# Three residual layers: attention, gated recurrence, and state-space with windowed attention

A Trainium2 kernel in Tile, and a series of changes to it. Each change is traced through the code, then its result is given.

The kernel keeps the residual stream of 256 tokens in eight resident tiles `self.x` and applies an attention mixer, a recurrent mixer and a combined state-space and windowed-attention mixer, each followed by a feed-forward stage. The weights in `WEIGHTS` arrive by DMA on the sync queue into four `wr` buffers, and `split_w` divides each piece marked `split` into a high part `wh` on ScalarE and a remainder `wl` on VectorE for float32r matmuls, most of whose `pg` results in PSUM `evac` sums into `slot` tiles. Norm statistics are squares from ScalarE, summed over partitions by a ones-matmul in `stat_rs`, and the inverse root `rs` is applied later through `rsb`. Generators driven by `spawn`, `tick` and `finish` interleave tasks such as `ada_task` with the main stream. Semaphores are derived from tile accesses, and a tile owns a buffer of its tag from its first write until its last access.

## The inputs

The reference program's inputs, by name, type and shape:

~~~text
x: float32 [1, 256, 2048]
norm_mix: float32 [2, 2048]
norm_ffn: float32 [2, 2048]
attn_w_qkv: float32 [1, 2048, 3072]
attn_q_gain: float32 [1, 128]
attn_k_gain: float32 [1, 128]
attn_w_o: float32 [1, 2048, 2048]
rnn_w_in: float32 [1, 2048, 4096]
rnn_conv_w: float32 [1, 4, 2048]
rnn_conv_b: float32 [1, 2048]
rnn_w_a: float32 [1, 2, 8, 256, 256]
rnn_b_a: float32 [1, 2, 2048]
rnn_w_i: float32 [1, 2, 8, 256, 256]
rnn_b_i: float32 [1, 2, 2048]
rnn_lambda: float32 [1, 2, 2048]
rnn_w_out: float32 [1, 2048, 2048]
ffn_w_gate: float32 [2, 2048, 5632]
ffn_w_up: float32 [2, 2048, 5632]
ffn_w_down: float32 [2, 5632, 2048]
c_2: float32 [1, 2048]
w_ada_2: float32 [1, 2048, 12288]
b_ada_2: float32 [1, 12288]
g_pre_mix_2: float32 [1, 2048]
g_post_mix_2: float32 [1, 2048]
w_in_2: float32 [1, 2048, 2304]
attn_sinks_2: float32 [1, 16]
lam_re_2: float32 [1, 64, 64]
lam_im_2: float32 [1, 64, 64]
log_step_2: float32 [1, 64]
ssm_b_re_2: float32 [1, 64, 64, 16]
ssm_b_im_2: float32 [1, 64, 64, 16]
ssm_c_re_2: float32 [1, 64, 16, 64]
ssm_c_im_2: float32 [1, 64, 16, 64]
ssm_d_2: float32 [1, 64, 16]
w_glu_2: float32 [1, 1024, 1024]
g_attn_out_2: float32 [1, 1024]
g_ssm_out_2: float32 [1, 1024]
w_out_2: float32 [1, 2048, 2048]
g_pre_ffn_2: float32 [1, 2048]
g_post_ffn_2: float32 [1, 2048]
w_up_2: float32 [1, 2048, 11264]
conv_w_2: float32 [1, 3, 11264]
conv_b_2: float32 [1, 11264]
w_down_2: float32 [1, 5632, 2048]
~~~

## The kernel

This version passes the check below. Parts that the changes do not touch are left out, as marked.

~~~python
from contextlib import ExitStack
import numpy as np
import concourse.bass as bass
import concourse.tile as tile
from concourse import mybir
F32 = mybir.dt.float32
F32R = mybir.dt.float32r
AF = mybir.ActivationFunctionType
ALU = mybir.AluOpType
AX = mybir.AxisListType
PSUM = bass.MemoryType.PSUM
DRAM = bass.MemoryType.DRAM
T = 256
D = 2048
DFF = 5632
EPS = 1e-6
NKT = 4
MUL, ADD, SUB, MAX, BYP = ALU.mult, ALU.add, ALU.subtract, ALU.max, ALU.bypass
VEC = [
    ("norm_mix0", 16), ("norm_mix1", 16), ("norm_ffn0", 16), ("norm_ffn1", 16),
    ("q_gain", 1), ("k_gain", 1),
    ("conv_w", 64), ("conv_b", 16), ("b_a", 32), ("b_i", 32), ("lam", 32),
    ("b_ada", 96), ("g_pre_mix", 16), ("g_post_mix", 16), ("g_pre_ffn", 16), ("g_post_ffn", 16),
    ("c", 16), ("g_attn", 8), ("g_ssm", 8), ("ssm_d", 8),
    ("conv_w2", 264), ("conv_b2", 88),
    ("lam_re", 32), ("lam_im", 32), ("log_step", 32), ("sinks", 16),
]
VOFF = {}
# ... lines 29 to 32 left out
NVEC = _o
WEIGHTS = ["wqkv", "wo", "wg0", "wu0", "wd0", "wrin", "wgt", "wrout", "wg1", "wu1", "wd1",
           "win2", "wout2", "wglu", "wup2", "wdn2"]
def ktiles(k0, k1):
    n = k1 - k0
    cnt = -(-n // NKT)
    out, a = [], k0
    for i in range(cnt):
        b = k0 + (n * (i + 1) + cnt - 1) // cnt
        out.append((a, b))
        a = b
    return out
class Build:
    def __init__(self, ctx, tc, A, stop=None):
        self.tc, self.nc, self.A, self.stop = tc, tc.nc, A, stop
        e = ctx.enter_context
        self.cp = e(tc.tile_pool(name="cp", bufs=1))
        self.wp = e(tc.tile_pool(name="wp", bufs=3))
        self.sp = e(tc.tile_pool(name="sp", bufs=1))
        self.pg = e(tc.tile_pool(name="pg", bufs=2, space=PSUM))
        self.pa = e(tc.tile_pool(name="pa", bufs=4, space=PSUM))
        self.dp = e(tc.tile_pool(name="dp", bufs=1, space=DRAM))
        self.tasks = []
    def slot(self, name, shape=(128, 2, 256), dtype=F32):
        return self.sp.tile(list(shape), dtype, tag="s", name=name, bufs=56)
    def half(self, name, shape=(128, 1, 256), dtype=F32):
        return self.sp.tile(list(shape), dtype, tag="h", name=name, bufs=14)
    def small(self, name, n):
        return self.sp.tile([128, n], F32, tag=f"m{n}", name=name, bufs=8)
    def const(self, name, shape, dtype=F32):
        return self.cp.tile(list(shape), dtype, tag=name, name=name, bufs=1)
    def bank(self, name="pa"):
        return self.pa.tile([128, 512], F32, tag="pa", name=name)
    def vec(self, name, i=0, n=None):
        o, w = VOFF[name]
        return self.vecs[:, o + i:o + (w if n is None else i + n)]
    def tt(self, out, a, b, op, eng=None):
        (eng or self.nc.vector).tensor_tensor(out=out, in0=a, in1=b, op=op)
    def ts(self, out, a, s1, op0, s2=None, op1=None, eng=None):
        if op1 is None:
            (eng or self.nc.vector).tensor_scalar(out=out, in0=a, scalar1=s1, scalar2=None, op0=op0)
        else:
            (eng or self.nc.vector).tensor_scalar(out=out, in0=a, scalar1=s1, scalar2=s2, op0=op0, op1=op1)
    def stt(self, out, a, s, b, op0, op1):
        self.nc.vector.scalar_tensor_tensor(out=out, in0=a, scalar=s, in1=b, op0=op0, op1=op1)
    def act(self, out, in_, func, **kw):
        self.nc.scalar.activation(out=out, in_=in_, func=func, **kw)
    def mm(self, out, lhsT, rhs, start=True, stop=True, **kw):
        self.nc.tensor.matmul(out, lhsT, rhs, start=start, stop=stop, **kw)
    def spawn(self, g, now=True):
        if now:
            try:
                next(g)
            except StopIteration:
                return g
        self.tasks.append(g)
        return g
    def tick(self):
        for g in list(self.tasks):
            try:
                next(g)
            except StopIteration:
                if g in self.tasks:
                    self.tasks.remove(g)
    def finish(self, *gs):
        for g in gs:
            for _ in g:
                pass
            if g in self.tasks:
                self.tasks.remove(g)
    LOAD_AHEAD, SPLIT_AHEAD = 4, 2
    def plan_weights(self):
        A = self.A
        S = []
        def add(key, aps, k0, k1, split=True):
            seq = []
            for (a, b) in ktiles(k0, k1):
                for bi, ap in enumerate(aps):
                    S.append((ap[:, a:b, :], b - a, split))
                    seq.append((bi, a, b))
            self.plan.append((key, len(aps), seq))
        def out_gemm(key, w, k0, k1):
            add((key, 0), [w[0], w[1]], k0, k1)
            for j in range(2, 8):
                add((key, j), [w[j]], k0, k1)
        def ffn(l):
            for h in range(2):
                for b in range(11 * h, 11 * h + 11):
                    add(("g", l, b), [A[f"wg{l}"][b]], 0, 16)
                    add(("u", l, b), [A[f"wu{l}"][b]], 0, 16)
                out_gemm(("d", l, h), A[f"wd{l}"], 22 * h, 22 * h + 22)
# ... lines 124 to 155 left out
    def load_w(self):
        ap, n, split = self.S[self.n_load]
        t = self.wp.tile([128, NKT, 256], F32, tag="wr", name="wr", bufs=4)
        self.nc.sync.dma_start(out=t[:, :n, :], in_=ap)
        self.wt[self.n_load] = t
        self.n_load += 1
    def split_w(self):
        i = self.n_split
        ap, n, split = self.S[i]
        self.n_split += 1
        if not split:
            return
        wr = self.wt[i]
        wh = self.wp.tile([128, NKT, 256], F32R, tag="wh", name="wh")
        wl = self.wp.tile([128, NKT, 256], F32R, tag="wl", name="wl")
        self.nc.scalar.copy(out=wh[:, :n, :], in_=wr[:, :n, :])
        self.tt(wl[:, :n, :], wr[:, :n, :], wh[:, :n, :].bitcast(F32), SUB)
        self.wt[i] = (wh, wl)
    def next_w(self):
        i = self.n_use
        while self.n_load < min(len(self.S), i + self.LOAD_AHEAD):
            self.load_w()
        while self.n_split < min(len(self.S), i + 1 + self.SPLIT_AHEAD):
            while self.n_load <= self.n_split:
                self.load_w()
            self.split_w()
        self.n_use += 1
        return self.wt.pop(i)
    def gemm(self, key, xs, kbase=0):
# ... lines 185 to 187 left out
        ps = [self.pg.tile([128, 2, 512], F32, tag="pg", name="pg") for _ in range(nb)]
# ... lines 189 to 201 left out
    def evac(self, ps, name="ev"):
        t = self.slot(name)
        self.nc.scalar.copy(out=t, in_=ps[:, :, 256:512])
        self.tt(t, ps[:, :, 0:256], t, ADD)
        return t
    def split_to(self, out, src, g=None, srcs=None):
        hi, lo = out[:, 0, :], out[:, 1, :]
        if g is None:
            self.nc.scalar.copy(out=hi, in_=src)
            self.tt(lo, src, hi.bitcast(F32), SUB)
        else:
            self.act(hi, src, AF.Copy, scale=g)
            self.stt(lo, src, g, hi.bitcast(F32), MUL, SUB)
    def stat(self, n):
        return {"acc": None, "n": n}
    def stat_add(self, s, x):
        sq = self.slot("sq")
        self.act(sq, x, AF.Square)
        if s["acc"] is None:
            s["acc"] = sq
        else:
            self.tt(s["acc"], s["acc"], sq, ADD, eng=self.nc.gpsimd)
    def stat_rs(self, s, perm=False, keep_v=False):
        ps = self.bank("psn")
        acc = s["acc"]
        self.mm(ps[:, 0:256], self.ones, acc[:, 0, :], start=True, stop=False)
        self.mm(ps[:, 0:256], self.ones, acc[:, 1, :], start=False, stop=True)
        v = self.half("v")
        w = self.half("w")
        src = ps[:, 0:256]
        if perm:
            self.ts(v.rearrange("p a (k i) -> p (a i) k", i=4),
                    src.rearrange("p (i k) -> p i k", i=4), 1.0 / s["n"], MUL, EPS, ADD)
        else:
            self.ts(v[:, 0, :], src, 1.0 / s["n"], MUL, EPS, ADD)
        rs = self.half("rs")
        if keep_v:
            self.nc.vector.tensor_copy(out=w, in_=v)
            v, w = w, v
            self.rsqrt(w, rs)
        else:
            self.rsqrt(v, rs)
        s["v"], s["rs"] = v, rs
    def rsqrt(self, v, y):
        self.act(y, v, AF.Ln)
        self.act(y, y, AF.Exp, scale=-0.5)
        self.tt(v, v, y, MUL)
        self.tt(v, v, y, MUL)
        self.ts(v, v, -0.5, MUL, 1.5, ADD)
        self.tt(y, y, v, MUL)
        return y
    def rsb(self, s):
        return s["rs"].to_broadcast([128, 2, 256])
    def new_xc(self):
        return [self.slot(f"xc{k}", dtype=F32R) for k in range(16)]
    def split_x(self, j, g, xc):
        for m in range(2):
            k = 2 * j + m
            xc[k] = self.slot("xc", dtype=F32R)
            self.split_to(xc[k], self.x[j][:, m, :], self.vec(g, k, 1))
    def add_x(self, j, ps):
        self.tt(self.x[j], self.x[j], ps[:, :, 0:256], ADD)
        self.tt(self.x[j], self.x[j], ps[:, :, 256:512], ADD)
    def proj_x(self, key, xs, kbase=0, st=None, g=None, xc=None):
        def one(j, ps):
            self.add_x(j, ps)
            if st is None:
                return
            self.stat_add(st, self.x[j])
            if g is not None:
                self.split_x(j, g, xc)
            yield
        for j in [0] + list(range(2, 8)):
            ps = self.gemm((key, j), xs, kbase)
            for i, p in enumerate(ps):
                self.spawn(one(j + i, p))
    def stat_task(self, st, **kw):
        def run():
            yield
            yield
            self.stat_rs(st, **kw)
        return run()
    def setup(self):
        nc, A = self.nc, self.A
        self.x = [self.const(f"x{j}", [128, 2, 256]) for j in range(8)]
        self.vecs = self.const("vecs", [128, NVEC])
        self.ct = self.const("ct", [128, 1152])
        self.ones = self.const("ones", [128, 128])
        nc.sync.dma_start(out=self.vecs, in_=A["vecs"])
        for j in range(8):
            nc.sync.dma_start(out=self.x[j], in_=A["x"][j])
        nc.vector.memset(self.ones, 1.0)
        self.xpad = [self.const(f"xpad{i}", [128, 2, 260]) for i in range(4)]
        for t in self.xpad:
            nc.gpsimd.memset(t, 0.0)
        self.ident = self.ct[:, 0:128]
        self.rotT = self.ct[:, 128:256]
        self.ropeC = self.ct[:, 256:512].rearrange("p (a t) -> p a t", a=1).to_broadcast([128, 2, 256])
        self.ropeS = self.ct[:, 512:768].rearrange("p (a t) -> p a t", a=1).to_broadcast([128, 2, 256])
        self.mask = self.ct[:, 768:1152]
        self.plan_weights()
        self.n_gemm = 0
        self.load_w()
        self.load_w()
        nc.sync.dma_start(out=self.ct, in_=A["ct"])
    def attention(self, xc):
        nc = self.nc
        st = self.st
        kg = self.const("kg", [128, 1])
        self.ts(kg, self.vec("k_gain"), 128.0 ** -0.5, MUL)
        epsv = self.half("epsv")
        self.ts(epsv, st["v"], EPS, MUL)
        epsb = epsv.to_broadcast([128, 2, 256])
        def qk(ps, gain, out):
            q = self.evac(ps, "q")
            sq = self.slot("qsq")
            self.act(sq, q, AF.Square)
            out.append(q)
            yield
            yield
            pss = self.bank("pss")
            self.mm(pss, self.ones, sq.rearrange("p a t -> p (a t)"))
            m = sq
            self.stt(m, pss.rearrange("p (a t) -> p a t", a=2), 1.0 / 128, epsb, MUL, ADD)
            f = self.rsqrt(m, self.slot("qf"))
            self.stt(q, q, gain, f, MUL, MUL)
            yield
            yield
            psr = self.bank("psr")
            self.mm(psr, self.rotT, q.rearrange("p a t -> p (a t)"))
            t1 = self.slot("qt")
            self.tt(t1, psr.rearrange("p (a t) -> p a t", a=2), self.ropeS, MUL)
            self.tt(q, q, self.ropeC, MUL, eng=nc.gpsimd)
            self.tt(q, q, t1, ADD)
            yield
        def vtask(ps, out):
            v = self.evac(ps, "v")
            self.tt(v, v, self.rsb(st), MUL)
            yield
            yield
            pst = self.bank("pst")
# ... lines 343 to 352 left out
        def heads(j, ps):
# ... lines 354 to 359 left out
            P = []
            for hh in range(2):
# ... lines 362 to 365 left out
                nm = self.small("nm", 2)
                nc.vector.tensor_reduce(out=nm, in_=p3, axis=AX.X, op=MAX, negate=True)
                p = self.slot("P")
                sm = self.small("sm", 2)
                for qt in range(2):
                    self.act(p[:, qt, :], p3[:, qt, :], AF.Exp, bias=nm[:, qt:qt + 1],
                             accum_out=sm[:, qt:qt + 1])
                r = self.small("r", 2)
                nc.vector.reciprocal(out=r, in_=sm)
                for qt in range(2):
                    self.ts(p[:, qt, :], p[:, qt, :], r[:, qt:qt + 1], MUL)
                P.append(p)
                yield
            yield
            PT = []
# ... lines 381 to 405 left out
        for b in range(2):
            ps, = self.gemm(("qkv", 2 + b), xc)
            ktasks.append(self.spawn(vtask(ps, V[b])))
        hts = []
        for j in range(8):
            ps, = self.gemm(("qkv", 4 + j), xc)
            hts.append(self.spawn(heads(j, ps)))
        self.finish(*ktasks)
        self.finish(*hts)
        return hc
    def ffn(self, l, xc, st, strs, g, st2, xc2):
        nc = self.nc
        for half in range(2):
            hc = []
            def gate(ps, out):
                t = self.evac(ps, "ga")
                self.tt(t, t, self.rsb(st), MUL)
                self.act(t, t, AF.Silu)
                out.append(t)
            def up(ps, out):
                u = self.evac(ps, "up")
                self.tt(u, u, self.rsb(st), MUL)
                s = out.pop()
                self.tt(u, u, s, MUL)
                for m in range(2):
                    h = self.slot("hc", dtype=F32R)
                    self.split_to(h, u[:, m, :])
                    hc.append(h)
            for b in range(11 * half, 11 * half + 11):
                o = []
                ps, = self.gemm(("g", l, b), xc)
                if strs is not None:
                    self.finish(strs)
                    strs = None
                gate(ps, o)
                ps, = self.gemm(("u", l, b), xc)
                up(ps, o)
            if half == 0:
                self.proj_x(("d", l, 0), hc, 0)
            else:
                self.proj_x(("d", l, 1), hc, 22, st2, g, xc2)
    def recurrent(self, xc, st, strs):
        nc = self.nc
        lam = self.vec("lam")
        sp8, nsp8 = self.const("sp8", [128, 32]), self.const("nsp8", [128, 32])
        w = [self.const(f"spw{i}", [128, 32]) for i in range(4)]
        self.ts(w[0], lam, -1.0, MUL)
        self.tt(w[1], w[0], lam, MAX)
        self.act(w[1], w[1], AF.Exp, scale=-1.0)
        self.ts(w[2], w[1], 2.0, ADD)
        nc.vector.reciprocal(out=w[2], in_=w[2])
        self.tt(w[1], w[1], w[2], MUL)
        self.tt(w[2], w[1], w[1], MUL)
        self.ts(w[3], w[2], 1.0 / 17, MUL, 1.0 / 15, ADD)
        for n in (13, 11, 9, 7, 5, 3, 1):
            self.tt(w[3], w[3], w[2], MUL)
            self.ts(w[3], w[3], 1.0 / n, ADD)
        self.tt(w[3], w[3], w[1], MUL)
        self.ts(w[0], w[0], 0.0, MAX)
        self.stt(w[3], w[3], 2.0, w[0], MUL, ADD)
        self.ts(sp8, w[3], 8.0, MUL)
        self.ts(nsp8, w[3], -8.0, MUL)
        xpad = self.xpad
        xv = [None] * 8
        def conv(n, ps):
            t = self.evac(ps, "xb")
            xp = xpad[n % 2]
            self.tt(xp[:, :, 2:258], t, self.rsb(st), MUL)
            yield
            o = xv[n] = self.slot("xv")
            for m in range(2):
                c = 2 * n + m
                self.act(o[:, m, :], xp[:, m, 0:256], AF.Identity, scale=self.vec("conv_w", c, 1),
                         bias=self.vec("conv_b", c, 1))
                for k in range(1, 4):
                    self.stt(o[:, m, :], xp[:, m, k:k + 256], self.vec("conv_w", 16 * k + c, 1),
                             o[:, m, :], MUL, ADD)
        cts = []
        for n in range(8):
            ps, = self.gemm(("xb", n), xc)
            if n == 0:
                self.finish(strs)
            cts.append(self.spawn(conv(n, ps)))
        outs = [None] * 8
        G = {}
        def ybtask(n, ps):
            t = self.evac(ps, "yb")
            self.tt(t, t, self.rsb(st), MUL)
            G[n, "y"] = t
        def gates(n):
# ... lines 496 to 498 left out
            for d in range(2):
                wr = self.next_w()
                ps = self.pg.tile([128, 2, 512], F32, tag="pg", name="pgt")
# ... lines 502 to 513 left out
                for m in range(2):
                    c = 16 * d + 2 * n + m
                    self.act(th[:, m, :], r[:, m, :], AF.Tanh, scale=sp8[:, c:c + 1])
                self.tt(i, i, xv[n], MUL, eng=nc.gpsimd)
                G[n, d] = (r, i, th)
                self.tick()
        def lru(ns):
# ... lines 521 to 523 left out
            for n in ns:
                for d in range(2):
                    r, i, th = G[n, d]
                    for m in range(2):
                        c = 16 * d + 2 * n + m
                        self.act(r[:, m, :], r[:, m, :], AF.Exp, scale=nsp8[:, c:c + 1])
                yield
            for n in ns:
# ... lines 532 to 574 left out
        return rc
    def ada_task(self):
        nc = self.nc
        ca = self.const("c_act", [128, 16])
        ada = self.ada = self.const("ada", [128, 96])
        self.act(ca, self.vec("c"), AF.Silu)
        aw = {}
        def load(i):
            if i < 384:
                aw[i] = self.slot("aw")
                nc.gpsimd.dma_start(out=aw[i].rearrange("p a t -> p (a t)"), in_=self.A["wada"][i // 16, i % 16])
        load(0)
        load(1)
        f2 = "p a t -> p (a t)"
        for ct in range(24):
            acc = self.slot("aacc")
            for k in range(16):
                i = ct * 16 + k
                load(i + 2)
                if k == 0:
                    self.ts(acc, aw.pop(i), ca[:, 0:1], MUL)
                else:
                    self.stt(acc, aw.pop(i), ca[:, k:k + 1], acc, MUL, ADD)
                yield
            ps = self.bank("psada")
            for f in range(4):
                self.mm(ps[:, f:f + 1], acc.rearrange(f2)[:, f * 128:(f + 1) * 128], self.ones[:, 0:1])
            self.tt(ada[:, ct * 4:ct * 4 + 4], ps[:, 0:4], self.vec("b_ada", ct * 4, 4), ADD)
    def every(self, n, g):
        for _ in g:
            for _ in range(n):
                yield
# ... lines 607 to 610 left out
        def V():
            n[0] += 1
            return self.const(f"sv{n[0]}", [128, 32])
# ... lines 614 to 663 left out
    def csq(self, c, s, tmp):
        self.tt(tmp[1], c, s, MUL)
        self.tt(tmp[2], c, c, MUL)
        self.tt(tmp[3], s, s, MUL)
        self.tt(c, tmp[2], tmp[3], SUB)
        self.ts(s, tmp[1], 2.0, MUL)
    def ssm_task(self):
# ... lines 671 to 673 left out
        self.d_bt = dp.tile([8, 2, 128, 512], F32, name="d_bt")
        self.d_ca = dp.tile([2, 4, 128, 32, 32], F32, name="d_ca")
        self.d_kt = dp.tile([8, 128, 512], F32, name="d_kt")
        self.d_rt = dp.tile([3, 128, 2048], F32, name="d_rt")
# ... lines 678 to 711 left out
        for q in range(4):
            js = slice(8 * q, 8 * q + 8)
            def vb(v):
                return v[:, js].rearrange("p (j a) -> p j a", a=1).to_broadcast([128, 8, 32])
            def H(n):
                return self.half(n, (128, 8, 32))
            def cmul(vr, vi, x):
                yr, yi = H("yr"), H("yi")
                t = H("t")
                for o, p, qq, op in ((yr, vr, vi, SUB), (yi, vi, vr, ADD)):
                    self.tt(t, x[0], vb(p), MUL, eng=pool)
                    self.tt(o, x[1], vb(qq), MUL, eng=pool)
                    self.tt(o, t, o, op, eng=pool)
                    yield
                return yr, yi
            B = H("br"), H("bi")
            C = H("cr"), H("ci")
# ... lines 729 to 732 left out
            B = yield from cmul(self.fr, self.fi, B)
# ... lines 734 to 737 left out
            for d in range(5):
                if d:
                    C = yield from cmul(self.ar, self.ai, C)
# ... lines 741 to 764 left out
            for lag in range(3, -1, -1):
# ... lines 766 to 777 left out
                if lag:
                    B = yield from cmul(self.ar, self.ai, B)
    def modulate(self, st, j, gp, sh, hx):
        t = self.slot("hx")
        self.tt(t, self.x[j], self.rsb(st), MUL)
        for m in range(2):
            k = 2 * j + m
            self.act(t[:, m, :], t[:, m, :], AF.Identity, scale=gp[:, k:k + 1], bias=sh[:, k:k + 1])
            hx[k] = self.slot("hh", dtype=F32R)
            self.split_to(hx[k], t[:, m, :])
    def gated(self, name, g, i):
        o = self.const(name, [128, 16])
        self.stt(o, self.ada[:, 16 * i:16 * i + 16], 1.0, self.vec(g), ADD, MUL)
        return o
    def mixer2(self, st):
# ... lines 793 to 799 left out
        def utask(n, ps):
            t = self.evac(ps, "ut")
            o = u[n] = self.slot("u", (128, 2, 4, 64))
            for m in range(2):
                nc.gpsimd.tensor_copy(out=o[:, m], in_=t[:, m, :].rearrange("p (k i) -> p i k", i=4))
            yield
# ... lines 806 to 808 left out
        def ssm(q):
            R = [self.slot(n, (128, 8, 64)) for n in ("rC", "rS", "rD")]
# ... lines 811 to 814 left out
            for cc in range(2):
                for i in range(2):
                    bt[cc, i] = self.slot("bt", (128, 4, 128))
                    nc.gpsimd.dma_start(out=bt[cc, i].rearrange("p a b -> p (a b)"), in_=self.d_bt[2 * q + cc, i])
            yield
            yield
# ... lines 821 to 823 left out
            for g in range(4):
                psz = self.bank("psz").rearrange("p (i c k) -> p i c k", i=4, c=2)
                pr = slice(32 * g, 32 * g + 32)
                for i in range(2):
                    for cc in range(2):
                        for lag in range(4):
                            self.mm(psz[:, i, cc, :], bt[cc, i][pr, lag, :], u[q][pr, cc, lag, :],
                                    start=(lag == 0), stop=(lag == 3), tile_position=(32 * g, 0))
                    nc.scalar.copy(out=z[i].rearrange("p (c g) k -> p g c k", c=2)[:, g], in_=psz[:, i, :, :])
            yield
# ... lines 834 to 842 left out
            for s, v in ((b, a), (d, c)):
                nc.vector.tensor_tensor_scan(out=s.rearrange(f), data0=D1, data1=v.rearrange(f),
                                             initial=0.0, op0=MUL, op1=ADD)
            yield
            pool = nc.gpsimd
            e, g_ = self.slot("e", (128, 8, 64)), self.slot("g", (128, 8, 64))
            self.tt(a, b, C, MUL)
# ... lines 850 to 854 left out
            X = (a, c)
            yield
            for cc in range(2):
                ci = 2 * q + cc
                kt = self.slot("kt", (128, 4, 128))
                nc.gpsimd.dma_start(out=kt.rearrange("p d n -> p (d n)"), in_=self.d_kt[ci])
                ca = []
                for i in range(2):
                    t = self.slot("ca", (128, 4, 4, 32))
                    nc.gpsimd.dma_start(out=t, in_=self.d_ca[i, :, :, 4 * ci:4 * ci + 4, :]
                                        .rearrange("l p j n -> p l j n"))
                    ca.append(t)
                yield
                yield
                psy = self.bank("psy")
                y3 = psy[:, 0:256].rearrange("p (i k) -> p i k", i=4)
                for dl in range(4):
                    self.mm(y3[:, dl:4, :], kt[:, dl, :], u[q][:, cc, 0:4 - dl, :],
                            start=(dl == 0), stop=True, skip_group_check=True)
                for jj in range(4):
                    for lag in range(4):
                        for i in range(2):
                            self.mm(y3[32 * jj:32 * jj + 32, lag, 1:64], ca[i][:, lag, jj, :],
                                    X[i][:, 4 * cc + jj, 0:63], start=False,
                                    stop=True, skip_group_check=True,
                                    tile_position=(0, 32 * jj))
                if cc == 0:
                    zf[q] = self.slot("zf")
                self.act(zf[q][:, cc, :], psy[:, 0:256], AF.Gelu_apprx_tanh)
                zc[ci] = self.slot("zc", dtype=F32R)
                self.split_to(zc[ci], zf[q][:, cc, :])
                yield
        sts = []
        pend = []
        for key in (0, 2, 3):
            pss = self.gemm(("in2", key), hx)
            for i, ps in enumerate(pss):
                self.finish(self.spawn(utask(key + i, ps)))
                sts.append(self.spawn(ssm(key + i)))
        ps, = self.gemm(("in2", 4), hx)
        kv = self.evac(ps, "kv")
        k2, v2 = kv[:, 0, :], kv[:, 1, :]
        VP = []
        def vtask():
# ... lines 899 to 903 left out
            for hh in range(2):
                t = self.half("vp", (128, 2, 128))
                nc.gpsimd.memset(t, 0.0)
                o = slice(64 * hh, 64 * hh + 64)
                nc.scalar.copy(out=t[:, :, o], in_=pst[:, 0:256].rearrange("p (a d) -> p a d", a=2)[:, :, o])
                VP.append(t)
            yield
        vt = self.spawn(vtask())
        sta, ac = self.stat(1024), [None] * 8
        def swa(j, q):
            yield
            yield
            P = []
            for hh in range(2):
# ... lines 918 to 923 left out
                self.tt(p, pss[:, 0:384], self.mask, ADD)
                mx, nm, sm, es, r = (self.small(n, 2) for n in ("smx", "snm", "ssm", "ses", "sr"))
                nc.vector.tensor_reduce(out=mx[:, 0:1], in_=p[:, 0:128], axis=AX.X, op=MAX)
                nc.vector.tensor_reduce(out=mx[:, 1:2], in_=p[:, 128:384], axis=AX.X, op=MAX)
                sink = self.vec("sinks", h, 1)
                self.ts(mx, mx, 0.125, MUL, sink, MAX)
                self.ts(nm, mx, -1.0, MUL)
                for i, v in ((0, slice(0, 128)), (1, slice(128, 384))):
                    self.act(p[:, v], p[:, v], AF.Exp, bias=nm[:, i:i + 1], scale=0.125,
                             accum_out=sm[:, i:i + 1])
                self.act(es, nm, AF.Exp, bias=sink)
                self.tt(sm, sm, es, ADD)
                nc.vector.reciprocal(out=r, in_=sm)
                for i, v in ((0, slice(0, 128)), (1, slice(128, 384))):
                    self.ts(p[:, v], p[:, v], r[:, i:i + 1], MUL)
                P.append(p)
                yield
            yield
            PT = []
# ... lines 943 to 966 left out
        for b in range(4):
            ps, = self.gemm(("in2", 5 + b), hx)
            q = self.evac(ps, "q2")
            for m in range(2):
                if len(ats) >= 2:
                    self.finish(ats[-2])
                ats.append(self.spawn(swa(2 * b + m, q[:, m, :])))
        self.finish(vt, *ats)
        self.stat_rs(sta)
        mix = [None] * 8
        for j in [0] + list(range(2, 8)):
            pss = self.gemm((("out2a"), j), ac)
            for i, ps in enumerate(pss):
                t = mix[j + i] = self.evac(ps, "mix")
                self.tt(t, t, self.rsb(sta), MUL)
        self.finish(*sts)
        sts_, sc = self.stat(1024), [None] * 8
        def glu(b, ps):
            t = self.evac(ps, "gl")
# ... lines 986 to 988 left out
            for m in range(2):
                k = 2 * b + m
                sc[k] = self.slot("sc", dtype=F32R)
                g = self.vec("g_ssm", k, 1)
                tp = t[:, m, :].rearrange("p (i k) -> p i k", i=4)
                hi = sc[k][:, 0, :].rearrange("p (k i) -> p i k", i=4)
                lo = sc[k][:, 1, :].rearrange("p (k i) -> p i k", i=4)
                self.act(hi, tp, AF.Copy, scale=g)
                self.stt(lo, tp, g, hi.bitcast(F32), MUL, SUB)
        for b in range(4):
            ps, = self.gemm(("glu", b), zc)
            glu(b, ps)
        self.stat_rs(sts_, perm=True)
        stm = self.stat(D)
        for j in [0] + list(range(2, 8)):
            pss = self.gemm((("out2b"), j), sc, 8)
            for i, ps in enumerate(pss):
                t = self.evac(ps, "mix2")
                self.tt(t, t, self.rsb(sts_), MUL)
                self.tt(mix[j + i], mix[j + i], t, ADD)
                self.stat_add(stm, mix[j + i])
        self.stat_rs(stm)
        return mix, stm
    def post(self, mix, st, gg, st2=None, out=False):
        for j in range(8):
            t = mix[j]
            self.tt(t, t, self.rsb(st), MUL)
            for m in range(2):
                k = 2 * j + m
                self.stt(self.x[j][:, m, :], t[:, m, :], gg[:, k:k + 1], self.x[j][:, m, :], MUL, ADD)
            if st2 is not None:
                self.stat_add(st2, self.x[j])
            if out:
                self.nc.sync.dma_start(out=self.A["out"][j], in_=self.x[j])
    def ffn2(self, st):
        nc = self.nc
        gp = self.gated("gp_f", "g_pre_ffn", 4)
        sh = self.ada[:, 48:64]
        hx = [None] * 16
        for j in range(8):
            self.modulate(st, j, gp, sh, hx)
        xpad = self.xpad
        ff = [None] * 8
        stf = self.stat(D)
        def conv(b, g, ps):
            t = self.slot("cv")
            nc.scalar.copy(out=t, in_=ps[:, :, 256:512])
            xp = xpad[2 * g + b % 2]
            self.tt(xp[:, :, 2:258], ps[:, :, 0:256], t, ADD)
            for m in range(2):
                c = 44 * g + 2 * b + m
                self.act(t[:, m, :], xp[:, m, 2:258], AF.Identity, scale=self.vec("conv_w2", 176 + c, 1),
                         bias=self.vec("conv_b2", c, 1))
                for k in (1, 0):
                    self.stt(t[:, m, :], xp[:, m, k:k + 256], self.vec("conv_w2", 88 * k + c, 1),
                             t[:, m, :], MUL, ADD)
            return t
        for half in range(2):
            hc = []
            for b in range(11 * half, 11 * half + 11):
                if b == 0:
                    psv, psg = self.gemm(("ug2", 0), hx)
                    v = conv(b, 0, psv)
                else:
                    psv, = self.gemm(("u2", b), hx)
                    v = conv(b, 0, psv)
                    psg, = self.gemm(("g2", b), hx)
                g = conv(b, 1, psg)
                self.act(g, g, AF.Gelu_apprx_tanh)
                self.tt(v, v, g, MUL)
                for m in range(2):
                    h = self.slot("hc", dtype=F32R)
                    self.split_to(h, v[:, m, :])
                    hc.append(h)
            for j in [0] + list(range(2, 8)):
                pss = self.gemm(((("d2", half)), j), hc, 22 * half)
                for i, ps in enumerate(pss):
                    if half == 0:
                        ff[j + i] = self.evac(ps, "ff")
                    else:
                        f = ff[j + i]
                        self.tt(f, f, ps[:, :, 0:256], ADD)
                        self.tt(f, f, ps[:, :, 256:512], ADD)
                        self.stat_add(stf, f)
        self.stat_rs(stf)
        return ff, stf
    def run(self):
        nc = self.nc
        self.setup()
        xc = [None] * 16
        st = self.st = self.stat(D)
        for j in range(8):
            self.stat_add(st, self.x[j])
            self.split_x(j, "norm_mix0", xc)
        self.stat_rs(st, keep_v=True)
        hc = self.attention(xc)
        st = self.stat(D)
        xc = [None] * 16
        self.proj_x("wo", hc, 0, st, "norm_ffn0", xc)
        if self.stop == "attn":
            return self.output()
        strs = self.spawn(self.stat_task(st))
        ada = self.spawn(self.ada_task())
        st2, xc2 = self.stat(D), [None] * 16
        self.ffn(0, xc, st, strs, "norm_mix1", st2, xc2)
        if self.stop == "ffn0":
            self.finish(ada)
            return self.output()
        strs = self.spawn(self.stat_task(st2))
        rc = self.recurrent(xc2, st2, strs)
        st, xc = self.stat(D), [None] * 16
        self.proj_x("wrout", rc, 0, st, "norm_ffn1", xc)
        self.finish(ada)
        if self.stop == "rnn":
            return self.output()
        strs = self.spawn(self.stat_task(st))
        ssm = self.spawn(self.ssm_task())
        st2 = self.stat(D)
        self.ffn(1, xc, st, strs, None, st2, None)
        self.finish(ssm)
        if self.stop == "ffn1":
            return self.output()
        self.stat_rs(st2)
        mix, stm = self.mixer2(st2)
        st = self.stat(D)
        self.post(mix, stm, self.gated("gg_m", "g_post_mix", 2), st)
        if self.stop == "mix2":
            return self.output()
        self.stat_rs(st)
        ff, stf = self.ffn2(st)
        self.post(ff, stf, self.gated("gg_f", "g_post_ffn", 5), out=True)
    def output(self):
        for j in range(8):
            self.nc.sync.dma_start(out=self.A["out"][j], in_=self.x[j])
def build(tc, A, stop=None):
    with ExitStack() as ctx:
        b = Build(ctx, tc, A, stop)
        with tc.manual_schedule():
            b.run()
def pretile(w):
    k, m = w.shape
    return np.ascontiguousarray(w.reshape(k // 128, 128, m // 256, 256).transpose(2, 1, 0, 3))
def cols(v):
    return np.asarray(v).reshape(-1, 128).T
def host_tables():
    ct = np.zeros((128, 1152), np.float32)
    ct[:, 0:128] = np.eye(128, dtype=np.float32)
    for m in range(128):
        if m % 64 < 32:
            ct[m + 32, 128 + m] = -1.0
        else:
            ct[m - 32, 128 + m] = 1.0
    fr = (np.float32(10000.0) ** (-np.arange(32, dtype=np.float32) / np.float32(32))).astype(np.float32)
    t = np.arange(T)
    f = np.arange(128)
# ... lines 1144 to 1155 left out
def prepare(I):
    I = {k: np.asarray(v) for k, v in I.items()}
    A = {}
# ... lines 1159 to 1170 left out
    A["wgt"] = np.ascontiguousarray(g.transpose(2, 4, 0, 1, 3, 5)).reshape(8, 128, 8, 256)
    A["wrout"] = pretile(I["rnn_w_out"][0])
    perm = np.concatenate([np.concatenate([np.arange(64) + 64 * j, np.arange(64) + 64 * (j + 8)])
                           for j in range(8)])
# ... lines 1175 to 1209 left out
def kernel(**inputs):
    import concourse.bacc as _bacc
    from concourse.bass_utils import run_bass_kernel_spmd as _run
    A = prepare(inputs)
    nc = _bacc.Bacc("TRN2", target_bir_lowering=False, num_devices=1)
    aps, arrays = {}, {}
    for n, a in A.items():
        arrays[f"in_{n}"] = a
        aps[n] = nc.dram_tensor(f"in_{n}", a.shape, mybir.dt.from_np(a.dtype), kind="ExternalInput").ap()
    aps["out"] = nc.dram_tensor("out_0_dram", (8, 128, 2, T), F32, kind="ExternalOutput").ap()
# ... lines 1220 to 1225 left out
~~~

## The check

Each version is built for the chip and then run in the instruction-level simulator with its race detector on. The run must end, and the outputs must be finite and agree with the reference within bounds. A version can fail by a data race (a PSUM bank conflict among them), a semaphore race, a deadlock, NaN or inf, wrong values, a read of memory that it has not written, or a refusal by the build. The simulator fills memory that was never written with NaN and refuses most reads of bytes that still belong to an earlier tile. Tile gives a tile its slot at its first write; tiles of one tag take their slots in the order in which the code first writes them, while other ready work may be reordered; a deadlock over slots is found when the kernel is built.

## Change 1, to the kernel above

~~~diff
--- before.py
+++ after.py
@@ -876,7 +876,7 @@
                         for i in range(2):
                             self.mm(y3[32 * jj:32 * jj + 32, lag, 1:64], ca[i][:, lag, jj, :],
                                     X[i][:, 4 * cc + jj, 0:63], start=False,
-                                    stop=True, skip_group_check=True,
+                                    stop=(i == 1 and lag == 3), skip_group_check=True,
                                     tile_position=(0, 32 * jj))
                 if cc == 0:
                     zf[q] = self.slot("zf")
@@ -1080,7 +1080,7 @@
         for j in range(8):
             self.stat_add(st, self.x[j])
             self.split_x(j, "norm_mix0", xc)
-        self.stat_rs(st, keep_v=True)
+        self.stat_rs(st)
         hc = self.attention(xc)
         st = self.stat(D)
         xc = [None] * 16
~~~

The change sets `stop` on the `ca` matmuls into `y3` only where `i == 1 and lag == 3`, and calls the first `stat_rs` without `keep_v`. Two things are to be checked: whether every column of `psy` holds its finished sum when the `Gelu_apprx_tanh` reads it, and whether the `st["v"]` that `attention` scales into `epsv` gives `qk` a term that keeps the outputs within bounds.

Per `cc`, `psy` receives 36 matmuls: four from `kt` and 4 × 4 × 2 = 32 from `ca`. The `kt` one with `dl == 0` has `start=True` and covers all 256 columns on 128 partitions, so every later one adds. The new condition holds for 4 of the 32. The Trainium skill, "PSUM — Partial Sum Buffer", states that `last_mm` has no observable effect. All 36 carry `skip_group_check=True`, so a group left without its `stop` is not checked. The `Gelu_apprx_tanh` depends on all 36 writers and reads finished sums.

Without `keep_v`, `self.rsqrt(v, rs)` works in `v` itself: two multiplications by `y` bring it to about 1, and `-0.5, MUL, 1.5, ADD` leaves about 1. `rs` is unaffected. `epsv` becomes `EPS` × 1 instead of `EPS` × v, so `qk` adds 1e-6 to a mean of 128 squares.

The guard stays positive. It moves `f` by a relative 5e-7 · |1 − 1/v| over the normalised head's mean square, a shift near the seventh digit for activations of ordinary size.

Verdict: it passes the check.

Result: the version passed the check.

## Change 2, to the kernel above

~~~diff
--- before.py
+++ after.py
@@ -323,8 +323,9 @@
             self.mm(pss, self.ones, sq.rearrange("p a t -> p (a t)"))
             m = sq
             self.stt(m, pss.rearrange("p (a t) -> p a t", a=2), 1.0 / 128, epsb, MUL, ADD)
-            f = self.rsqrt(m, self.slot("qf"))
-            self.stt(q, q, gain, f, MUL, MUL)
+            self.act(m, m, AF.Ln)
+            self.act(m, m, AF.Exp, scale=-0.5)
+            self.stt(q, q, gain, m, MUL, MUL)
             yield
             yield
             psr = self.bank("psr")
@@ -465,7 +466,9 @@
         self.stt(w[3], w[3], 2.0, w[0], MUL, ADD)
         self.ts(sp8, w[3], 8.0, MUL)
         self.ts(nsp8, w[3], -8.0, MUL)
-        xpad = self.xpad
+        xpad = [self.const(f"xpad{i}", [128, 2, 260]) for i in range(2)]
+        for t in xpad:
+            nc.gpsimd.memset(t, 0.0)
         xv = [None] * 8
         def conv(n, ps):
             t = self.evac(ps, "xb")
~~~

The change computes the inverse root in `qk` in place in `m` with `Ln` and `Exp` alone, and has `recurrent` create and zero its own `xpad0` and `xpad1`. Two things are to be checked: whether `m` is accurate enough for the outputs' bounds, and whether the `self.xpad` tiles from `setup` still own their bytes wherever `ffn2` uses them.

In `qk`, `m` holds the mean square plus the `epsb` term, and `AF.Ln` followed by `AF.Exp` with `scale=-0.5` gives its inverse root. What `rsqrt` does beyond these two only refines that same value, and the softmax `p` in `heads` already takes `AF.Exp` unrefined. The accuracy of `m` suffices.

`const` passes `tag=name` and `bufs=1`, so tag `xpad0` has one buffer. `setup` writes it first, and `self.xpad` stays in use: in `ffn2`, `xp = xpad[2 * g + b % 2]` selects index 0 for `g` = 0 and the eleven even `b`. The buffer is released only after those accesses. The new `xpad0` in `recurrent` needs that same buffer at its `nc.gpsimd.memset(t, 0.0)`.

The circle closes. The memset waits for `ffn2`; `conv(0, ps)` waits for the memset; `xv[0]`, then `rc`, then `self.proj_x("wrout", rc, 0, st, "norm_ffn1", xc)` wait for `conv`; `ffn2` reads `self.x`, which that projection updates. With `recurrent` stopped, weights are no longer consumed and `load_w` finds its four `wr` buffers held too. The build deadlocks.

Verdict: it deadlocks.

Result: the version deadlocked.

~~~text
DeadlockException: Deadlock detected!
Tile xpad0_10037 (needed by I-10039, InstMemset from kernel.py::471) is waiting for a slot of tag 'xpad0' (without tag= or offset=, a tile's tag is its name) of pool 'cp' (bufs=1); all of that tag's slots are held by xpad0_95.
Tile wr_10219 (needed by I-10220, InstDMACopy from kernel.py::159) is waiting for a slot of tag 'wr' (without tag= or offset=, a tile's tag is its name) of pool 'wp' (bufs=4); all of that tag's slots are held by wr_10105, wr_10130, wr_10160, wr_10194.
If the tiles on a line above must be live at the same time, raise bufs= for their tag or give some of them another tag.
  line 1223, in kernel: with tile.TileContext(nc) as tc:
~~~

## Change 3, on top of change 1

~~~diff
--- before.py
+++ after.py
@@ -227,7 +227,6 @@
         self.mm(ps[:, 0:256], self.ones, acc[:, 0, :], start=True, stop=False)
         self.mm(ps[:, 0:256], self.ones, acc[:, 1, :], start=False, stop=True)
         v = self.half("v")
-        w = self.half("w")
         src = ps[:, 0:256]
         if perm:
             self.ts(v.rearrange("p a (k i) -> p (a i) k", i=4),
@@ -235,21 +234,9 @@
         else:
             self.ts(v[:, 0, :], src, 1.0 / s["n"], MUL, EPS, ADD)
         rs = self.half("rs")
-        if keep_v:
-            self.nc.vector.tensor_copy(out=w, in_=v)
-            v, w = w, v
-            self.rsqrt(w, rs)
-        else:
-            self.rsqrt(v, rs)
+        self.act(rs, v, AF.Ln)
+        self.act(rs, rs, AF.Exp, scale=-0.5)
         s["v"], s["rs"] = v, rs
-    def rsqrt(self, v, y):
-        self.act(y, v, AF.Ln)
-        self.act(y, y, AF.Exp, scale=-0.5)
-        self.tt(v, v, y, MUL)
-        self.tt(v, v, y, MUL)
-        self.ts(v, v, -0.5, MUL, 1.5, ADD)
-        self.tt(y, y, v, MUL)
-        return y
     def rsb(self, s):
         return s["rs"].to_broadcast([128, 2, 256])
     def new_xc(self):
@@ -323,8 +310,9 @@
             self.mm(pss, self.ones, sq.rearrange("p a t -> p (a t)"))
             m = sq
             self.stt(m, pss.rearrange("p (a t) -> p a t", a=2), 1.0 / 128, epsb, MUL, ADD)
-            f = self.rsqrt(m, self.slot("qf"))
-            self.stt(q, q, gain, f, MUL, MUL)
+            self.act(m, m, AF.Ln)
+            self.act(m, m, AF.Exp, scale=-0.5)
+            self.stt(q, q, gain, m, MUL, MUL)
             yield
             yield
             psr = self.bank("psr")
@@ -876,7 +864,7 @@
                         for i in range(2):
                             self.mm(y3[32 * jj:32 * jj + 32, lag, 1:64], ca[i][:, lag, jj, :],
                                     X[i][:, 4 * cc + jj, 0:63], start=False,
-                                    stop=(i == 1 and lag == 3), skip_group_check=True,
+                                    stop=True, skip_group_check=True,
                                     tile_position=(0, 32 * jj))
                 if cc == 0:
                     zf[q] = self.slot("zf")
~~~

The change removes `rsqrt` and its refinement step, computes `rs` and the factor in `qk` with `Ln` and `Exp` alone, and restores `stop=True` on the `ca` matmuls. Two things are to be checked: whether the unrefined `rs` and `m` keep the outputs within bounds, and whether `st["v"]` holds the mean square plus `EPS` when `attention` forms `epsv`.

Both places now run `AF.Ln` and then `AF.Exp` with `scale=-0.5`, which is exp(−½ ln v), the inverse root. The removed lines formed y·(1.5 − 0.5·v·y²), whose fixed point is that same value, so only the tables' error is exposed. The Trainium skill, "ScalarE: Activation LUTs", gives exp at most 187 ULP over [-10,10], a relative 2e-5, and an error of `Ln` enters halved. The softmax `p` in `heads` already uses `AF.Exp` unrefined. Factors this close in `rs` and `m` keep the outputs within bounds.

`self.ts(v[:, 0, :], src, 1.0 / s["n"], MUL, EPS, ADD)` writes the mean square plus `EPS`. `Ln` reads `v` but writes `rs`, and `Exp` works inside `rs`, whereas the version it starts from brought `v` in place to about 1. `s["v"]` therefore names an untouched tile, which keeps its `h` buffer through the read in `self.ts(epsv, st["v"], EPS, MUL)`. `epsv` is `EPS` × v, the term an unscaled `q` needs.

The `ca` matmuls still use `start=False` and `skip_group_check=True`, so `stop=True` leaves their sums alone.

Verdict: it passes the check.

Result: the version passed the check.
